# PSUM bank placement of the final RMS norm's two column-sum groups (LastSums and LastNorm)

A Trainium2 kernel in raw Bass, reviewed for correctness before it was run.

## The reference

~~~python
import math
import jax
import jax.numpy as jnp
from jax import lax
import numpy as np
D_MODEL = 1024
BATCH = 1
SEQ = 256
DEPTH = 2
DEC_BATCH = 8
DEC_SEQ = 1
PAST_LEN = 2048
PAGE_SIZE = 128
F32 = jnp.float32
EPS = 1e-6
CHUNK = 128
N_EVEN = (DEPTH + 1) // 2
N_ODD = DEPTH // 2
D_FF = 2816
SSD_D_INNER = 2 * D_MODEL
SSD_HEAD_DIM = 64
SSD_HEADS = SSD_D_INNER // SSD_HEAD_DIM
SSD_GROUPS = 4
SSD_D_STATE = 128
SSD_CONV = 4
SSD_CONV_CH = SSD_D_INNER + 2 * SSD_GROUPS * SSD_D_STATE
RET_HEADS = 4
RET_QK = D_MODEL
RET_V = 2 * D_MODEL
RET_DK = RET_QK // RET_HEADS
RET_DV = RET_V // RET_HEADS
ROPE_BASE = 10000.0
AB_SIZES = (SSD_D_INNER, SSD_CONV_CH, SSD_HEADS, RET_QK, RET_QK, RET_V, RET_V)
IN_AB = sum(AB_SIZES)
M_HEADS = 4
M_QK = D_MODEL // 2
M_V = D_MODEL
M_DK = M_QK // M_HEADS
M_DV = M_V // M_HEADS
C_SIZES = (M_QK, M_QK, M_V, M_HEADS, M_HEADS, M_V)
IN_C = sum(C_SIZES)
MEM_LEN = 256
X_HEADS = 4
X_HEAD_DIM = D_MODEL // X_HEADS
kernel_name = 'hybrid_ssd_retention_mlstm_macaron_step'
def _split(a, sizes):
    return jnp.split(a, np.cumsum(sizes)[:-1].tolist(), axis=-1)
def _to_chunks(a, c):
    b, l = a.shape[:2]
    return jnp.moveaxis(a.reshape(b, l // c, c, *a.shape[2:]), 1, 0)
def _from_chunks(a):
    n, b, c = a.shape[:3]
    return jnp.moveaxis(a, 0, 1).reshape(b, n * c, *a.shape[3:])
def group_rms(x, groups):
    shp = x.shape
    xf = x.astype(F32).reshape(*shp[:-1], groups, shp[-1] // groups)
    xf = xf * lax.rsqrt(jnp.mean(xf * xf, axis=-1, keepdims=True) + EPS)
    return xf.reshape(shp).astype(x.dtype)
def rmsnorm(x, g):
    return group_rms(x, 1) * g
def swiglu(x, w_in, w_out):
    g, u = jnp.split(x @ w_in, 2, axis=-1)
    return (jax.nn.silu(g) * u) @ w_out
def rotary(x, pos):
    half = x.shape[-1] // 2
    inv = jnp.exp(-math.log(ROPE_BASE) * jnp.arange(half, dtype=F32) / half)
    ang = pos.astype(F32)[:, None] * inv
    cos = jnp.cos(ang)[None, :, None, :]
    sin = jnp.sin(ang)[None, :, None, :]
    xf = x.astype(F32)
    x1, x2 = xf[..., :half], xf[..., half:]
    return jnp.concatenate([x1 * cos - x2 * sin, x1 * sin + x2 * cos], axis=-1).astype(x.dtype)
def causal_conv(u, buf, w, b):
    l = u.shape[1]
    full = jnp.concatenate([buf.astype(u.dtype), u], axis=1)
    out = b + sum(full[:, j:j + l] * w[j] for j in range(SSD_CONV))
    return out, full[:, l:]
def ssd_scan(x, dt, a, bm, cm, h0):
    bsz, l, nh, hp = x.shape
    g = SSD_GROUPS
    r = nh // g
    ns = bm.shape[-1]
    c = math.gcd(l, CHUNK)
    dt = dt.astype(F32)
    da = (dt * a.astype(F32)).reshape(bsz, l, g, r)
    xdt = x.astype(F32).reshape(bsz, l, g, r, hp) * dt.reshape(bsz, l, g, r)[..., None]
    mask = jnp.tril(jnp.ones((c, c), bool))[None, :, :, None, None]
    def step(h, inp):
        xc, dac, bc, cc = inp
        cs = jnp.cumsum(dac, axis=1)
        seg = cs[:, :, None] - cs[:, None, :]
        decay = jnp.exp(jnp.where(mask, seg, -jnp.inf))
        att = jnp.einsum('btgn,bsgn->btsg', cc, bc)[..., None] * decay
        y = jnp.einsum('btsgr,bsgrp->btgrp', att, xc)
        y = y + jnp.einsum('btgn,bgrpn->btgrp', cc, h) * jnp.exp(cs)[..., None]
        last = cs[:, -1]
        w = jnp.exp(last[:, None] - cs)
        h = h * jnp.exp(last)[..., None, None] + jnp.einsum('bsgr,bsgrp,bsgn->bgrpn', w, xc, bc)
        return h, y
    h_init = h0.astype(F32).reshape(bsz, g, r, hp, ns)
    hT, ys = lax.scan(step, h_init, (_to_chunks(xdt, c), _to_chunks(da, c),
                                     _to_chunks(bm.astype(F32), c), _to_chunks(cm.astype(F32), c)))
    y = _from_chunks(ys).reshape(bsz, l, nh, hp)
    return y.astype(x.dtype), hT.reshape(bsz, nh, hp, ns).astype(h0.dtype)
def retention_scan(q, k, v, s0):
    bsz, l, nh, dk = q.shape
    c = math.gcd(l, CHUNK)
    lg = jnp.log1p(-jnp.exp2(-5.0 - jnp.arange(nh, dtype=F32)))
    idx = jnp.arange(c, dtype=F32)
    diff = idx[:, None] - idx[None, :]
    decay = jnp.exp(jnp.where((diff >= 0)[..., None], diff[..., None] * lg, -jnp.inf))
    inner = jnp.exp((idx[:, None] + 1.0) * lg)
    tail = jnp.exp((c - 1.0 - idx)[:, None] * lg)
    carry_decay = jnp.exp(c * lg)
    def step(s, inp):
        qc, kc, vc = inp
        att = jnp.einsum('bthd,bshd->btsh', qc, kc) * decay
        y = jnp.einsum('btsh,bshe->bthe', att, vc) + jnp.einsum('bthd,bhde->bthe', qc, s) * inner[:, :, None]
        s = s * carry_decay[:, None, None] + jnp.einsum('bshd,sh,bshe->bhde', kc, tail, vc)
        return s, y
    sT, ys = lax.scan(step, s0.astype(F32), (_to_chunks(q.astype(F32), c), _to_chunks(k.astype(F32), c),
                                            _to_chunks(v.astype(F32), c)))
    return _from_chunks(ys).astype(v.dtype), sT.astype(s0.dtype)
def mlstm_scan(q, k, v, i_pre, f_pre, c0, n0, m0):
    bsz, l, nh, dk = q.shape
    c = math.gcd(l, CHUNK)
    mask = jnp.tril(jnp.ones((c, c), bool))[None, :, :, None]
    logf = jax.nn.log_sigmoid(f_pre.astype(F32))
    def step(carry, inp):
        cmat, nvec, m = carry
        qc, kc, vc, ic, lfc = inp
        b = jnp.cumsum(lfc, axis=1)
        g = ic - b
        mt = b + jnp.maximum(m[:, None], lax.cummax(g, axis=1))
        w = jnp.exp(jnp.where(mask, g[:, None] + (b - mt)[:, :, None], -jnp.inf))
        a = jnp.einsum('bthd,bshd->btsh', qc, kc) * w
        inter = jnp.exp(b + m[:, None] - mt)
        num = jnp.einsum('btsh,bshe->bthe', a, vc) + jnp.einsum('bthd,bhde->bthe', qc, cmat) * inter[..., None]
        den = a.sum(axis=2) + jnp.einsum('bthd,bhd->bth', qc, nvec) * inter
        hc = num / jnp.maximum(jnp.abs(den), jnp.exp(-mt))[..., None]
        m_new = mt[:, -1]
        wl = jnp.exp(g + (b[:, -1] - m_new)[:, None])
        dp = jnp.exp(b[:, -1] + m - m_new)
        cmat = cmat * dp[..., None, None] + jnp.einsum('bsh,bshd,bshe->bhde', wl, kc, vc)
        nvec = nvec * dp[..., None] + jnp.einsum('bsh,bshd->bhd', wl, kc)
        return (cmat, nvec, m_new), hc
    init = (c0.astype(F32), n0.astype(F32), m0.astype(F32))
    (cT, nT, mT), hs = lax.scan(step, init, (_to_chunks(q.astype(F32), c), _to_chunks(k.astype(F32), c),
                                             _to_chunks(v.astype(F32), c), _to_chunks(i_pre.astype(F32), c),
                                             _to_chunks(logf, c)))
    return (_from_chunks(hs).astype(v.dtype), cT.astype(c0.dtype), nT.astype(n0.dtype), mT.astype(m0.dtype))
def mixer_ab(h, pos, conv_buf, ssm_h, ret_s, w_in, conv_w, conv_b, dt_bias, a_log, d_skip, ssd_norm, w_out):
    bsz, l, _ = h.shape
    z, xbc, dt_raw, rq, rk, rv, rg = _split(h @ w_in, AB_SIZES)
    xbc, conv_buf = causal_conv(xbc, conv_buf, conv_w, conv_b)
    xbc = jax.nn.silu(xbc)
    xs, bm, cm = _split(xbc, (SSD_D_INNER, SSD_GROUPS * SSD_D_STATE, SSD_GROUPS * SSD_D_STATE))
    xs = xs.reshape(bsz, l, SSD_HEADS, SSD_HEAD_DIM)
    dt = jax.nn.softplus((dt_raw + dt_bias).astype(F32))
    a = -jnp.exp(a_log.astype(F32))
    y, ssm_h = ssd_scan(xs, dt, a, bm.reshape(bsz, l, SSD_GROUPS, SSD_D_STATE),
                        cm.reshape(bsz, l, SSD_GROUPS, SSD_D_STATE), ssm_h)
    y = (y + xs * d_skip[:, None]).reshape(bsz, l, SSD_D_INNER) * jax.nn.silu(z)
    y = group_rms(y, SSD_GROUPS) * ssd_norm
    q = rotary(rq.reshape(bsz, l, RET_HEADS, RET_DK), pos)
    k = rotary(rk.reshape(bsz, l, RET_HEADS, RET_DK), pos) * (RET_DK ** -0.5)
    v = rv.reshape(bsz, l, RET_HEADS, RET_DV)
    r, ret_s = retention_scan(q, k, v, ret_s)
    r = jax.nn.silu(rg) * group_rms(r.reshape(bsz, l, RET_V), RET_HEADS)
    return jnp.concatenate([y, r], axis=-1) @ w_out, conv_buf, ssm_h, ret_s
def mixer_c(h, c0, n0, m0, w_in, i_bias, f_bias, norm_g, w_out):
    bsz, l, _ = h.shape
    q, k, v, ig, fg, o = _split(h @ w_in, C_SIZES)
    q = q.reshape(bsz, l, M_HEADS, M_DK)
    k = k.reshape(bsz, l, M_HEADS, M_DK) * (M_DK ** -0.5)
    v = v.reshape(bsz, l, M_HEADS, M_DV)
    hh, c0, n0, m0 = mlstm_scan(q, k, v, ig + i_bias, fg + f_bias, c0, n0, m0)
    hh = group_rms(hh.reshape(bsz, l, M_V), M_HEADS) * norm_g
    return (jax.nn.sigmoid(o) * hh) @ w_out, c0, n0, m0
def mem_kv(mem, norm_g, w_kv):
    bsz = mem.shape[0]
    k, v = jnp.split(rmsnorm(mem, norm_g) @ w_kv, 2, axis=-1)
    return (k.reshape(bsz, MEM_LEN, X_HEADS, X_HEAD_DIM), v.reshape(bsz, MEM_LEN, X_HEADS, X_HEAD_DIM))
def cross_attn(h, k, v, w_q, w_o):
    bsz, l, _ = h.shape
    q = (h @ w_q).reshape(bsz, l, X_HEADS, X_HEAD_DIM)
    s = jnp.einsum('blhd,bmhd->bhlm', q, k.astype(q.dtype)).astype(F32) * (X_HEAD_DIM ** -0.5)
    p = jax.nn.softmax(s, axis=-1).astype(h.dtype)
    o = jnp.einsum('bhlm,bmhd->blhd', p, v.astype(h.dtype)).reshape(bsz, l, D_MODEL)
    return o @ w_o
def trunk(x, pos, mem_k, mem_v, conv_buf, ssm_h, ret_s, mc, mn, mm, p):
    conv_new, ssm_new, ret_new, mc_new, mn_new, mm_new = [], [], [], [], [], []
    for layer in range(DEPTH):
        x = x + 0.5 * swiglu(rmsnorm(x, p['norm_ffn1'][layer]), p['w_ffn1_in'][layer], p['w_ffn1_out'][layer])
        hn = rmsnorm(x, p['norm_mix'][layer])
        e = layer // 2
        if layer % 2 == 0:
            out, cb, sh, rs = mixer_ab(hn, pos, conv_buf[e], ssm_h[e], ret_s[e], p['w_in_ab'][e],
                                       p['ssd_conv_w'][e], p['ssd_conv_b'][e], p['ssd_dt_bias'][e],
                                       p['ssd_a_log'][e], p['ssd_d'][e], p['ssd_norm'][e], p['w_out_ab'][e])
            conv_new.append(cb)
            ssm_new.append(sh)
            ret_new.append(rs)
        else:
            out, c1, n1, m1 = mixer_c(hn, mc[e], mn[e], mm[e], p['w_in_c'][e], p['mlstm_i_bias'][e],
                                      p['mlstm_f_bias'][e], p['mlstm_norm'][e], p['w_out_c'][e])
            mc_new.append(c1)
            mn_new.append(n1)
            mm_new.append(m1)
        x = x + out
        x = x + cross_attn(rmsnorm(x, p['norm_xattn'][layer]), mem_k[layer], mem_v[layer],
                           p['w_xq'][layer], p['w_xo'][layer])
        x = x + 0.5 * swiglu(rmsnorm(x, p['norm_ffn2'][layer]), p['w_ffn2_in'][layer], p['w_ffn2_out'][layer])
    return (rmsnorm(x, p['norm_final']), jnp.stack(conv_new), jnp.stack(ssm_new), jnp.stack(ret_new),
            jnp.stack(mc_new), jnp.stack(mn_new), jnp.stack(mm_new))
def setup_inputs(seed: int = 0) -> dict:
    key = jax.random.key(seed)
    keys = iter(jax.random.split(key, 48))
    def nrm(shape, scale):
        return jax.random.normal(next(keys), shape, F32) * scale
    def gain(shape):
        return 1.0 + nrm(shape, 0.02)
    dt0 = jnp.exp(jax.random.uniform(next(keys), (N_EVEN, SSD_HEADS), F32,
                                     minval=math.log(1e-3), maxval=math.log(1e-1)))
    return {
        'x_prompt': nrm((BATCH, SEQ, D_MODEL), 1.0),
        'x_sample': nrm((DEC_BATCH, DEC_SEQ, D_MODEL), 1.0),
        'cache_mem_k': nrm((DEPTH, DEC_BATCH, MEM_LEN, X_HEADS, X_HEAD_DIM), 1.0),
        'cache_mem_v': nrm((DEPTH, DEC_BATCH, MEM_LEN, X_HEADS, X_HEAD_DIM), 1.0),
        'state_conv': nrm((N_EVEN, DEC_BATCH, SSD_CONV - 1, SSD_CONV_CH), 1.0),
        'state_ssm': nrm((N_EVEN, DEC_BATCH, SSD_HEADS, SSD_HEAD_DIM, SSD_D_STATE), 0.3),
        'state_ret': nrm((N_EVEN, DEC_BATCH, RET_HEADS, RET_DK, RET_DV), 1.0),
        'state_mlstm_c': nrm((N_ODD, DEC_BATCH, M_HEADS, M_DK, M_DV), 0.3),
        'state_mlstm_n': nrm((N_ODD, DEC_BATCH, M_HEADS, M_DK), 0.3),
        'state_mlstm_m': nrm((N_ODD, DEC_BATCH, M_HEADS), 1.0),
        'mem_prompt': nrm((BATCH, MEM_LEN, D_MODEL), 1.0),
        'norm_ffn1': gain((DEPTH, D_MODEL)),
        'w_ffn1_in': nrm((DEPTH, D_MODEL, 2 * D_FF), D_MODEL ** -0.5),
        'w_ffn1_out': nrm((DEPTH, D_FF, D_MODEL), D_FF ** -0.5),
        'norm_mix': gain((DEPTH, D_MODEL)),
        'w_in_ab': nrm((N_EVEN, D_MODEL, IN_AB), D_MODEL ** -0.5),
        'ssd_conv_w': nrm((N_EVEN, SSD_CONV, SSD_CONV_CH), SSD_CONV ** -0.5),
        'ssd_conv_b': nrm((N_EVEN, SSD_CONV_CH), 0.02),
        'ssd_dt_bias': dt0 + jnp.log(-jnp.expm1(-dt0)),
        'ssd_a_log': jnp.log(jax.random.uniform(next(keys), (N_EVEN, SSD_HEADS), F32, minval=1.0, maxval=16.0)),
        'ssd_d': 1.0 + nrm((N_EVEN, SSD_HEADS), 0.1),
        'ssd_norm': gain((N_EVEN, SSD_D_INNER)),
        'w_out_ab': nrm((N_EVEN, SSD_D_INNER + RET_V, D_MODEL), (SSD_D_INNER + RET_V) ** -0.5),
        'w_in_c': nrm((N_ODD, D_MODEL, IN_C), D_MODEL ** -0.5),
        'mlstm_i_bias': nrm((N_ODD, M_HEADS), 0.5),
        'mlstm_f_bias': jnp.linspace(3.0, 6.0, M_HEADS, dtype=F32)[None] + nrm((N_ODD, M_HEADS), 0.1),
        'mlstm_norm': gain((N_ODD, M_V)),
        'w_out_c': nrm((N_ODD, M_V, D_MODEL), M_V ** -0.5),
        'norm_xattn': gain((DEPTH, D_MODEL)),
        'norm_mem': gain((DEPTH, D_MODEL)),
        'w_xq': nrm((DEPTH, D_MODEL, D_MODEL), D_MODEL ** -0.5),
        'w_xkv': nrm((DEPTH, D_MODEL, 2 * D_MODEL), D_MODEL ** -0.5),
        'w_xo': nrm((DEPTH, D_MODEL, D_MODEL), D_MODEL ** -0.5),
        'norm_ffn2': gain((DEPTH, D_MODEL)),
        'w_ffn2_in': nrm((DEPTH, D_MODEL, 2 * D_FF), D_MODEL ** -0.5),
        'w_ffn2_out': nrm((DEPTH, D_FF, D_MODEL), D_FF ** -0.5),
        'norm_final': gain((D_MODEL,)),
    }
def reference(x_prompt, x_sample, cache_mem_k, cache_mem_v, state_conv, state_ssm, state_ret,
              state_mlstm_c, state_mlstm_n, state_mlstm_m, mem_prompt,
              norm_ffn1, w_ffn1_in, w_ffn1_out, norm_mix, w_in_ab, ssd_conv_w, ssd_conv_b,
              ssd_dt_bias, ssd_a_log, ssd_d, ssd_norm, w_out_ab, w_in_c, mlstm_i_bias, mlstm_f_bias,
              mlstm_norm, w_out_c, norm_xattn, norm_mem, w_xq, w_xkv, w_xo, norm_ffn2, w_ffn2_in,
              w_ffn2_out, norm_final):
    p = dict(norm_ffn1=norm_ffn1, w_ffn1_in=w_ffn1_in, w_ffn1_out=w_ffn1_out, norm_mix=norm_mix,
             w_in_ab=w_in_ab, ssd_conv_w=ssd_conv_w, ssd_conv_b=ssd_conv_b, ssd_dt_bias=ssd_dt_bias,
             ssd_a_log=ssd_a_log, ssd_d=ssd_d, ssd_norm=ssd_norm, w_out_ab=w_out_ab, w_in_c=w_in_c,
             mlstm_i_bias=mlstm_i_bias, mlstm_f_bias=mlstm_f_bias, mlstm_norm=mlstm_norm, w_out_c=w_out_c,
             norm_xattn=norm_xattn, w_xq=w_xq, w_xo=w_xo, norm_ffn2=norm_ffn2, w_ffn2_in=w_ffn2_in,
             w_ffn2_out=w_ffn2_out, norm_final=norm_final)
    dt = x_prompt.dtype
    kv = [mem_kv(mem_prompt, norm_mem[layer], w_xkv[layer]) for layer in range(DEPTH)]
    mem_k_prompt = jnp.stack([pair[0] for pair in kv])
    mem_v_prompt = jnp.stack([pair[1] for pair in kv])
    (y_prompt, conv_p, ssm_p, ret_p, mc_p, mn_p, mm_p) = trunk(
        x_prompt, jnp.arange(SEQ), mem_k_prompt, mem_v_prompt,
        jnp.zeros((N_EVEN, BATCH, SSD_CONV - 1, SSD_CONV_CH), dt),
        jnp.zeros((N_EVEN, BATCH, SSD_HEADS, SSD_HEAD_DIM, SSD_D_STATE), dt),
        jnp.zeros((N_EVEN, BATCH, RET_HEADS, RET_DK, RET_DV), dt),
        jnp.zeros((N_ODD, BATCH, M_HEADS, M_DK, M_DV), dt),
        jnp.zeros((N_ODD, BATCH, M_HEADS, M_DK), dt),
        jnp.zeros((N_ODD, BATCH, M_HEADS), dt), p)
    (y_sample, conv_s, ssm_s, ret_s, mc_s, mn_s, mm_s) = trunk(
        x_sample, PAST_LEN + jnp.arange(DEC_SEQ), cache_mem_k, cache_mem_v,
        state_conv, state_ssm, state_ret, state_mlstm_c, state_mlstm_n, state_mlstm_m, p)
    return (y_prompt, y_sample, mem_k_prompt, mem_v_prompt, conv_p, conv_s, ssm_p, ssm_s,
            ret_p, ret_s, mc_p, mc_s, mn_p, mn_s, mm_p, mm_s)
_drawn_inputs = setup_inputs
def setup_inputs(seed=0):
    import zlib
    import numpy as np
    out = dict(_drawn_inputs(seed))
    spreads = {}
    factors = {'ssd_norm': 2.702,
     'mlstm_norm': 31.429,
     'norm_xattn': 8.0,
     'norm_mem': 2.848,
     'norm_ffn2': 5.152,
     'norm_final': 2.68}
    for name, (base, spread) in spreads.items():
        noise = np.random.default_rng([zlib.crc32(name.encode()), seed]).standard_normal(out[name].shape)
        drawn = base * np.exp(spread * noise) if base else spread * noise
        out[name] = jnp.asarray(drawn.astype(out[name].dtype))
    for name, factor in factors.items():
        out[name] = (out[name] * factor).astype(out[name].dtype)
    return out
~~~

## The kernel before

This version failed with a data race:

~~~text
PsumBankConflict: PSUM bank conflict (core 0): PE WRITE(psum) and the earlier DVE READ(psum) both use PSUM bank 0, partitions 0-31, and nothing orders them: the earlier instruction is DVE instruction #2252 and engine PE is only synchronized with DVE instructions through #2250. Two engines may not access one 2048-byte PSUM bank within the same 32-partition quadrant at the same time, reads included and whether or not their bytes overlap (here partitions 0-7 on DVE and 0-127 on PE): the bank is one single-ported RAM per partition and the hardware does not arbitrate. On trn2 the NEFF runs to completion and NRT reports TRAINIUM_NC_ERROR_TYPE_PSUM_COLLISION (NRT_EXEC_COMPLETED_WITH_ERR, code 1004), a colliding read can return corrupted data and a colliding Activation or DVE write is mostly dropped; measured for every pairing of a PE write, an Activation read or write and a DVE read or write in one block, clean across quadrants and across banks. Order the two with a semaphore wait, or put them on different banks. (neuron-cc's scheduler fences such pairs, in a pass concourse does not run; Tile serializes the accesses to each PSUM bank.)
[cut]
~~~

Parts that the change does not touch are left out, as marked.

~~~python
from contextlib import ExitStack
import numpy as np
import concourse.bass as bass
from concourse import mybir
F32 = mybir.dt.float32
F32R = mybir.dt.float32r
ALU = mybir.AluOpType
ACT = mybir.ActivationFunctionType
AX = mybir.AxisListType.X
P = 128
D = 1024
KD = D // P
NP = 256
NS = 8
T = NP + NS
FF = 2816
KF = FF // P
EPS = 1e-6
SSD_HEADS, SSD_P, SSD_G, SSD_N = 32, 64, 4, 128
SSD_IN = SSD_HEADS * SSD_P
CONV_CH = SSD_IN + 2 * SSD_G * SSD_N
CT = CONV_CH // P
RH, RDK, RDV = 4, 256, 512
MH, MDK, MDV = 4, 128, 256
XH, XD, MEM = 4, 256, 256
SLOTS = 4
CHUNK = 2048
LEAD = 2
def build(nc, A, O):
    with ExitStack() as ctx:
        sem_of = lambda name: ctx.enter_context(nc.semaphore(name))
# ... lines 32 to 46 left out
        ident = place("ident", [P, P])
        ones = place("ones", [P, P])
        g1 = place("g1", [P, 112])
        g2 = place("g2", [P, 120])
# ... lines 51 to 65 left out
        rstdm = place("rstdm", [P, 1, T])
        xt = place("xt", [P, 3, T])
        gate_at = top[0]
        sg = place("sg", [P, 2, T])
# ... lines 70 to 72 left out
        REG = top[0]
        psum = ctx.enter_context(nc.psum_tensor("psum", [P, 8, 512], F32))
        SSB = 4
# ... lines 76 to 106 left out
        stores = {"sp": 0, "pool": 0}
        tot = dict(nx=0, xq=0, xacc=0, chunk=0, use=0, ffn=0, gate=0, stores=0, sq=0, grp=0, app=0, xt=0, tp=0)
        def link(eng, which, ins):
            count[which] += 1
# ... lines 111 to 373 left out
        class Stat(Stage):
# ... lines 375 to 380 left out
            def act(S, e):
                for t in range(S.groups * S.g):
# ... lines 383 to 387 left out
                    if t % S.g == S.g - 1:
                        G = t // S.g
                        e.wait_ge(ss_done, S.q0 + t + 1)
                        nc.scalar.activation(S.out[:, G, 0:S.n], psum[:, SSB, 0:S.n], ACT.Sqrt, scale=1.0 / (S.g * P), bias=eps).then_inc(sd_done, 1)
            def pe(S, e):
                for t in range(S.groups * S.g):
                    G = S.g0 + t // S.g
# ... lines 395 to 398 left out
                    e.wait_ge(sq_ready, S.q0 + t + 1)
                    e.matmul(psum[:, SSB, 0:S.n], ones[:, :], sq[:, t % 2, 0:S.n], start=t % S.g == 0,
                             stop=t % S.g == S.g - 1).then_inc(ss_done, 1)
            def dve(S, e):
# ... lines 403 to 405 left out
        class Apply(Stage):
            def __init__(S, src, groups, g, rs, gcol, hi, lo, n=T, wait=None, out=None, groups_done=None):
                S.src, S.g, S.rs, S.gcol, S.hi, S.lo, S.n, S.tiles = src, g, rs, gcol, hi, lo, n, groups * g
                S.a0, S.x0, S.rgrp, S.wait, S.out = tot["app"], tot["xt"], tot["grp"] if groups_done is None else groups_done, wait, out
                if out is None:
                    tot["app"] += S.tiles
                    tot["xt"] += S.tiles
                stages.append(S)
            def scale(S, e, t):
                G = t // S.g
                if S.out is not None:
                    dst = S.out[:, t, 0:S.n]
                else:
                    if S.a0 + t >= 3:
                        e.wait_ge(xn_ready, S.a0 + t - 2)
                    dst = xt[:, (S.x0 + t) % 3, 0:S.n]
                if S.gcol is None:
                    return e.tensor_tensor(dst, S.src[:, t, 0:S.n], S.rs[:, G, 0:S.n], ALU.mult)
                return e.scalar_tensor_tensor(out=dst, in0=S.src[:, t, 0:S.n], scalar=g1[:, S.gcol + t:S.gcol + t + 1],
                                              in1=S.rs[:, G, 0:S.n], op0=ALU.mult, op1=ALU.mult)
            def sub(S, e, t):
                e.wait_ge(xh_done, S.a0 + t + 1)
                e.tensor_tensor(S.lo[:, t, 0:S.n], xt[:, (S.x0 + t) % 3, 0:S.n], S.hi[:, t, 0:S.n].bitcast(F32),
                                ALU.subtract).then_inc(xn_ready, 1)
            def dve(S, e):
# ... lines 431 to 443 left out
            def act(S, e):
                if S.out is not None:
                    return
                for t in range(S.tiles):
                    e.wait_ge(xt_done, S.x0 + t + 1)
                    nc.scalar.activation(S.hi[:, t, 0:S.n], xt[:, (S.x0 + t) % 3, 0:S.n], ACT.Copy).then_inc(xh_done, 1)
        def xn_wait():
            target = tot["app"]
            return lambda e: e.wait_ge(xn_ready, target)
        class XStat(Stage):
# ... lines 454 to 456 left out
            def pe(S, e):
                e.wait_ge(acc_done, S.acc)
                e.matmul(psum[:, 5, 0:T], ones[:, :], acc[:, 0, :], start=True, stop=False)
                e.matmul(psum[:, 5, 0:T], ones[:, :], acc[:, 1, :], start=False, stop=True).then_inc(xss_done, 1)
            def dve(S, e):
                e.wait_ge(xsd_done, S.n)
# ... lines 463 to 511 left out
        CONSTS = 16 * 3
# ... lines 513 to 524 left out
        class Head(Stage):
# ... lines 526 to 531 left out
            def pool(S, e):
# ... lines 533 to 535 left out
                e.memset(eps, EPS)
                e.memset(ones[:, :], 1.0).then_inc(ones_set, 1)
                e.dma_start(p1[80:88, :], A["norm_final"].rearrange("(t p) -> t p", p=P)).then_inc(p_in, 16)
                e.dma_start(p1[88:104, :], A["ssd_norm"].rearrange("l (t p) -> (l t) p", p=P)).then_inc(p_in, 16)
# ... lines 540 to 640 left out
        class Gains(Stage):
# ... lines 642 to 646 left out
            def dve(S, e):
                S.t(e)
        items = [([(p1[:, :], 112, P, 0)], lambda e, bank, par: mv(e, par, g1[:, 16:112], bank[:, 16:112])),
                 ([(p2[:, :], 120, P, 0)], lambda e, bank, par: mv(e, par, g2[:, :], bank[:, 0:120]))]
        gains_turn = behind(lambda: (Turn(items, ready=lambda e: (e.wait_ge(p_in, 80), e.wait_ge(gains_in, 64))), Gains()))
        sel_done = sem_of("sel_done")
# ... lines 653 to 741 left out
        SB = 5
# ... lines 743 to 748 left out
        def mixer_ab():
            W = A["w_in_ab"][0]
# ... lines 751 to 764 left out
            AR = 6
            at_ = place("at", [P, AR, 384], at=R2 + 26624)
            nscT = place("nscT", [P, 2, 32], at=R2 + 38912)
            XW = 8
# ... lines 769 to 787 left out
            hist_turn = behind(lambda: Turn([([(crow[:, t * P:(t + 1) * P], 24, P, (t - t0) * 24) for t in range(t0, t0 + 12)],
                   lambda e, bank, par, t0=t0: mv(e, par, hist[:, t0:t0 + 12, :], bank[:, 0:288].rearrange("p (t q) -> p t q", t=12)))
                  for t0 in (0, 12)], ready=at_least(conv_in, 16)))
            hist_ready = turned()
# ... lines 792 to 851 left out
            ut_turn = [behind(lambda: Turn([([(utail[:, t, :], P, 11, (t - t0) * P) for t in range(t0, t0 + 4)],
                       lambda e, bank, par, t0=t0: mv(e, par, ctok[:, t0 * P:(t0 + 4) * P], bank[0:11, :]))], ready=at_least(conv_own, t0 // 2 + 2)))
                       for t0 in range(0, CT, 4)]
            ct_ready = turned()
            pick = place("pick", [96, 32], F32R, at=R2 + 38784)
            srow = place("srow", [1, 96], at=R2 + 39168)
            class SmallNumbers(Stage):
                def pe(S, e):
                    e.wait_ge(small_in, 48)
                    for c in range(2):
                        e.matmul(psum[0:32, 5, c:c + 1], srow[0:1, 32 * c:32 * c + 32], ones[0:1, 0:1], start=True, stop=True)
                    for q in range(2):
                        m = e.matmul(psum[64 * q:64 * q + 64, 5, 2:18], ones[0:1, 0:64], srow[0:1, 64 + q:96:2], start=True, stop=True)
                    m.then_inc(d_in, 1)
                def dve(S, e):
# ... lines 867 to 917 left out
            class Rows(Stage):
# ... lines 919 to 922 left out
                def dve(S, e):
# ... lines 924 to 932 left out
                    for b in range(2):
                        s = slice(b * P, (b + 1) * P)
                        link(e, "dve", e.tensor_tensor_scan(rw[:, 4, s], ones[0:32, :], rw[:, 3, s], 0.0, ALU.mult, ALU.add))
                    c = lambda j: cols[0:32, j:j + 1]
                    link(e, "dve", e.tensor_scalar(rw[:, 5, 0:P], rw[:, 4, 0:P], rw[:, 4, P - 1:P], None, ALU.subtract))
# ... lines 938 to 964 left out
            items.append(([(v, 32, P, j * 32) for j, v in enumerate(srcs)],
                          lambda e, bank, par: mv(e, par, scT[:, :, :], bank[:, 0:224].rearrange("p (j h) -> p j h", j=7))))
            tm_turn = behind(lambda: Turn(items, ready=at_least(rows_done, 1)))
            sc_ready = turned()
# ... lines 969 to 998 left out
            class SSDStart(Stage):
                def pe(S, e):
                    tm_ready(e)
                    e.wait_ge(xbc_ready, 13)
                    for g in range(4):
                        if g == 3:
                            e.wait_ge(dte_ready, 1)
                        B, C = xbc[:, 16 + g, :], xbc[:, 20 + g, :]
# ... lines 1007 to 1046 left out
            HG = 4
# ... lines 1048 to 1083 left out
            TURNS = (0, 2, 1, 3)
# ... lines 1085 to 1154 left out
            LQ = Linear(W, 4, KD, 2, by_cols(W, 5152), (xnh, xnl), dve=rotary(qf, 0, lambda: LQ), per=3,
                        hooks={0: [ConvEnd(), Rows()], 1: [TurnX(9)], 2: tm_turn + [RowsThree(False)], 3: [SSDRows()]})
            LK = Linear(W, 4, KD, 2, by_cols(W, 6176), (xnh, xnl), dve=rotary(kf, 2, lambda: LK), per=3,
# ... lines 1158 to 1177 left out
            BC = place("BC", [40, 2, 512], F32R, at=norm_at)
# ... lines 1179 to 1184 left out
            for t in range(0, 16, 2):
                items.append(([(vf[:, t + q // 2, (q % 2) * P:(q % 2 + 1) * P], P, P, (q % 2) * 256 + (q // 2) * P) for q in range(4)],
                              lambda e, bank, par, t=t: mv(e, par, v_tm[:, :, t * P:(t + 2) * P], bank.rearrange("p (b n) -> p b n", b=2))))
            for h in range(4):
                def ev(e, bank, par, h=h):
                    for b in range(2):
                        ins = mv(e, par, k_tm[:, b, h * 256:(h + 1) * 256], bank[:, b * 256:(b + 1) * 256], scale=tail[:, 2 * h + b:2 * h + b + 1])
                    return ins
                items.append(([(kf[:, 2 * h + q // 2, (q % 2) * P:(q % 2 + 1) * P], P, P, (q % 2) * 256 + (q // 2) * P) for q in range(4)], ev))
# ... lines 1194 to 1356 left out
            N_RET = NS * RH
            QC = 0
# ... lines 1359 to 1377 left out
            class RetStart(Stage):
                def pe(S, e):
                    e.wait_ge(qk_made, 1)
                    e.wait_ge(hy_done, 8 * (2 * NS - 1))
                    for d in range(2):
                        m = e.matmul(psum[:, 5, QC:QC + 32], ones[:, :], qks[:, d:8:2, :], start=d == 0, stop=d == 1)
                    m.then_inc(qk_sum, 1)
                    e.wait_ge(rows_lo, v_rows_ready)
# ... lines 1386 to 1547 left out
            class RetSplit(Stage):
                def pe(S, e):
                    e.wait_ge(ret_tail, 3)
                    for t in range(4):
                        m = e.matmul(psum[:, 4, 0:RH * NS], ones[:, :], heads(sqs)[:, :, t, :], start=t == 0, stop=t == 3)
                    m.then_inc(ret_tail, 1)
                def dve(S, e):
# ... lines 1555 to 1637 left out
        X = {n: sem_of("x_" + n) for n in ("mem_in", "score", "nmax", "exp", "prob", "pv", "oh", "ol", "qb", "kused", "smax", "sexp", "sprob",
                                           "spv", "soh", "sol", "qh", "ql", "pm", "ost", "spo")}
        KR = 8
# ... lines 1641 to 1643 left out
        def cross_buffers():
            R = REG
# ... lines 1646 to 1673 left out
        def cross(layer):
            B = type("B", (), xbuf)
            lc = layer
            region_free = evicted()
            W = A["w_xkv"][layer]
# ... lines 1679 to 1696 left out
            mem_turn = behind(lambda: Turn([([(B.mtok[:, q % 2, (k + q // 2) * P:(k + q // 2 + 1) * P], P, P, q * P) for q in range(4)],
                lambda e, bank, par, k=k: mv(e, par, B.mT[:, k:k + 2, :], bank.rearrange("p (k n) -> p k n", k=2))) for k in range(0, KD, 2)],
                ready=at_least(X["mem_in"], 16 * (layer + 1))))
            mt = turned()
# ... lines 1701 to 1714 left out
            class SampleScores(Stage):
                def __init__(S, b):
                    S.b = b
                    S.bank = 4 + 2 * (b % 2)
                def pool(S, e):
                    for u in (2 * S.b, 2 * S.b + 1):
# ... lines 1721 to 1723 left out
                def pe(S, e):
# ... lines 1725 to 1729 left out
                    for q in range(2):
                        m = spread40(e, psum[:, S.bank + q, :], b, B.qr[0:40, q * 512:(q + 1) * 512])
                    m.then_inc(X["qb"], 1)
                def dve(S, e):
                    b = S.b
                    e.wait_ge(X["qb"], NS * lc + b + 1)
                    for m_ in range(2):
                        u = 2 * b + m_
                        e.wait_ge(kc_in[u % KR], 16 * (2 * NS // KR * lc + u // KR + 1))
                        for h in range(XH):
                            k = B.kc[u // 4 % 2][:, u % 4, h * XD:(h + 1) * XD]
                            ins = e.tensor_tensor_reduce(k, k, psum[:, S.bank + h // 2, (h % 2) * XD:(h % 2 + 1) * XD], XD ** -0.5, 0.0,
                                                         ALU.mult, ALU.add, B.sc[:, m_, b * XH + h:b * XH + h + 1])
                        ins.then_inc(X["kused"], 1)
            units = [SampleScores(b) for b in range(NS)]
            score_turn = behind(lambda: Turn([([(B.sc[:, m_, :], P, 32, m_ * P) for m_ in range(2)],
                lambda e, bank, par: mv(e, par, B.ps_[:, :], bank[0:32, 0:MEM]))], ready=at_least(X["kused"], 2 * NS * (lc + 1))))
            s_ready = turned()
            Linear(W, 4, KD, 2, by_cols(W, 0), (B.mh, B.ml), kwise=tot["app"] - KD, dve=copy_out(B.Kf, n=MEM), cols=MEM,
# ... lines 1749 to 1752 left out
            k_turn = behind(lambda: Turn([([(B.Kf[:, k0 + q, b * P:(b + 1) * P], P, P, q * P) for q in range(4)],
                lambda e, bank, par, b=b, k0=k0: mv(e, par, B.Kt[:, b, k0 * P:(k0 + 4) * P], bank)) for b in range(2) for k0 in (0, 4)], ready=k_out))
            kt_ready = turned()
            class SampleSoftmax(Stage):
# ... lines 1757 to 1767 left out
            prob_turn = behind(lambda: Turn([([(B.ps_[:, m_ * P:(m_ + 1) * P], 32, P, m_ * 32) for m_ in range(2)],
                lambda e, bank, par: mv(e, par, B.pTs[:, :], bank[:, 0:64]))], ready=at_least(X["sprob"], lc + 1)))
            ps_ready = turned()
            class MaskProbs(Stage):
# ... lines 1772 to 1873 left out
            def p_turn(h0):
                return behind(lambda: Turn([([(B.pp[:, 2 * h + lb, m * P:(m + 1) * P], P, P, m * 256 + lb * P) for m in range(2) for lb in range(2)],
                    lambda e, bank, par, h=h: mv(e, par, B.pT[:, h, :], bank)) for h in (h0, h0 + 1)], ready=at_least(X["prob"], 8 * lc + 2 * h0 + 4)))
            p_turns = [p_turn(0), p_turn(2)]
            pt_ready = turned()
# ... lines 1879 to 1902 left out
            SV, SP_, SC = [SampleValues(b) for b in range(NS)], [SplitValues(b) for b in range(NS)], [Scores(h) for h in range(XH)]
            LV = Linear(W, 4, KD, 2, by_cols(W, D), (B.mh, B.ml), dve=v_out, cols=256, turned=True, early=True,
# ... lines 1905 to 1922 left out
        def mixer_c():
            W = A["w_in_c"][0]
            R = REG
            NB = 9
# ... lines 1927 to 1960 left out
            S_ = {n: s for n, (s, _) in zip(names, steps_over)}
# ... lines 1962 to 1970 left out
            PAIRS = MH * NS // 2
# ... lines 1972 to 2000 left out
            class PromptGates(Stage):
                def dve(S, e):
# ... lines 2003 to 2007 left out
                    c = slice(0, NP)
                    go(e.tensor_tensor_scan(gr[:, 4, 0:P], ones[0:4, :], gr[:, 3, 0:P], 0.0, ALU.mult, ALU.add))
                    go(e.tensor_tensor_scan(gr[:, 4, P:NP], ones[0:4, :], gr[:, 3, P:NP], gr[:, 4, P - 1:P], ALU.mult, ALU.add))
                    go(e.tensor_tensor(gr[:, 5, c], gr[:, 0, c], gr[:, 4, c], ALU.subtract))
                    go(e.tensor_tensor_scan(gr[:, 2, c], gr[:, 5, c], gr[:, 5, c], 0.0, ALU.max, ALU.max))
# ... lines 2013 to 2120 left out
            class SampleSums(Stage):
                def pe(S, e):
                    need(e, "qn", 1)
                    need(e, "qkm", 4)
                    on(e.matmul(psum[:, 4, 0:64], ones[:, :], qn[:, :, :, :].rearrange("p j b h -> p (j b h)"), start=True, stop=True), "dns")
                def dve(S, e):
                    go = lambda ins: link(e, "dve", ins)
# ... lines 2128 to 2185 left out
            class Values(Stage):
                def __init__(S, h, before):
                    S.h, S.before = h, before
                def pe(S, e):
                    h = S.h
                    need(e, "att", h + 1)
                    S.before(e)
                    e.matmul(psum[:, 4, 0:NP], ones[:, :], ee[:, h, 0:NP], start=True, stop=False)
                    on(e.matmul(psum[:, 4, P:NP], ones[:, :], ee[:, h, NP:384], start=False, stop=True), "den")
                    need(e, "vt", h + 1)
                    for i in range(2):
# ... lines 2197 to 2331 left out
            class ColsNorm(Stage):
                def pe(S, e):
                    need(e, "tail", 5)
                    for i in range(2):
                        m = e.matmul(psum[:, 4, 0:32], ones[:, :], sqs[:, i:8:2, :], start=i == 0, stop=i == 1)
                    on(m, "tail")
                def dve(S, e):
                    go = lambda ins: link(e, "dve", ins)
                    go(e.tensor_tensor(vs, vs, g1[:, G_M:G_M + 8].unsqueeze(2).to_broadcast([P, 8, NS]), ALU.mult))
                    need(e, "tail", 6)
                    on(e.tensor_scalar(rss[:, :, :], psum[:, 4, 0:32].rearrange("p (h b) -> p h b", h=MH), 1.0 / MDV, EPS, ALU.mult, ALU.add), "tail")
                    need(e, "tail", 8)
                    go(e.reciprocal(rss[:, :, :], rss[:, :, :]))
                    go(e.tensor_tensor(vs4, vs4, rss[:, :, :].unsqueeze(2).to_broadcast([P, MH, 2, NS]), ALU.mult))
                def act(S, e):
                    need(e, "tail", 7)
                    on(nc.scalar.activation(rss[:, :, :], rss[:, :, :], ACT.Sqrt), "tail")
                    nc.scalar.activation(cols[:, 58:59], ones[:, 0:1], ACT.Sigmoid)
            class ColsSplit(Stage):
                def __init__(S, last):
                    S.t, S.n, S.gates = (slice(6, 8), 11, 4) if last else (slice(0, 6), 8, 3)
                def dve(S, e):
                    c = S.t
                    e.wait_ge(gate_ready, q_gate + S.gates)
                    on(e.tensor_tensor(vs[:, c, :], vs[:, c, :], so[:, c, NP:T], ALU.mult), "tail")
                    need(e, "tail", S.n + 2)
                    on(e.tensor_tensor(ol[:, c, NP:T], vs[:, c, :], oh[:, c, NP:T].bitcast(F32), ALU.subtract), "tail")
                def act(S, e):
                    need(e, "tail", S.n + 1)
                    on(nc.scalar.activation(oh[:, S.t, NP:T], vs[:, S.t, :], ACT.Copy), "tail")
            class Hold(Stage):
                def __init__(S, wait):
                    S.wait = wait
                def pe(S, e):
                    S.wait(e)
            def open_gate(e, l, par, use):
                d = so[:, 2 * l:2 * l + 2, :]
                e.wait_ge(gate_scaled, l + (q_gate + 1))
                nc.scalar.activation(d, d, ACT.Sigmoid).then_inc(gate_ready, 1)
            def scale_gate(e, l, par, use):
                e.tensor_tensor(so[:, 2 * l:2 * l + 2, :], psum[:, 2 * par:2 * par + 2, 0:T], rstd_two, ALU.mult).then_inc(gate_scaled, 1)
                e.wait_ge(gate_scaled, l + (q_gate + 1))
                nc.vector.memset(cols[:, 59:60], 0.0).then_inc(bank_free, 1)
            q_gate = tot["gate"]
            tot["gate"] += 4
            turns = behind(lambda: Turn([([(nrow[:, :], 32, P, 0)], lambda e, bank, par: mv(e, par, nT[:, :, :], bank[:, 0:32].rearrange("p (b h) -> p b h", b=NS))),
                                         ([(src, 4, P, j * 4) for j, src in enumerate((gr[:, 5, 0:P], gr[:, 5, P:NP], gr[:, 1, 0:P], gr[:, 1, P:NP]))],
                                          lambda e, bank, par: mv(e, par, gcs[:, :, :], bank[:, 0:16].rearrange("p (j h) -> p j h", j=4)))],
                                        ready=all_of(at_least(n_in, 16), needs("wl", 1))))
            turns_out = turned()
            Linear(W, 1, KD, 1, gate_parts, (xnh, xnl), kwise=tot["app"] - KD, ahead={0: behind(XStat)}, dve=gates)
            gates_out = evicted()
            Linear(W, 2, KD, 2, by_cols(W, 0), (xnh, xnl), dve=scaled_out(q), mid={0: [PromptGates()], 1: [SampleGates()]}, hooks={1: turns})
            k_use = tot["use"]
            Linear(W, 2, KD, 2, by_cols(W, 512), (xnh, xnl), dve=scaled_out(k, MDK ** -0.5),
                   mid={0: [SampleFactors()], 1: [Scores(0)]}, hooks={1: [MaskQ(), Scores(1), TurnK(0)]})
            v_use = tot["use"]
            g0 = tot["grp"]
            stats, norms, splits = [], [], []
            for h in range(MH):
                t2 = slice(2 * h, 2 * h + 2)
                stats.append(behind(lambda: Stat(v[:, t2, :], 1, 2, rstd4[:, h:h + 1, :], lambda e, t, h=h: need(e, "hh", h + 1) if t == 0 else None, n=NP)))
            stats_out = at_least(sd_done, g0 + 4)
            for h in range(MH):
                t2 = slice(2 * h, 2 * h + 2)
                norms.append(behind(lambda: Apply(v[:, t2, :], 1, 2, rstd4[:, h:h + 1, :], G_M + 2 * h, None, None, n=NP, out=v[:, t2, :], groups_done=g0 + h + 1)))
            v_split = tot["app"]
            for h in range(MH):
                t2 = slice(2 * h, 2 * h + 2)
                splits.append(behind(lambda: Apply(v[:, t2, :], 2, 1, so[:, t2, :], None, oh[:, t2, :], ol[:, t2, :], n=NP, wait=at_least(gate_ready, q_gate + h + 1),
                                                   groups_done=g0 + h + 1)))
            v_rows = [RowsV(0, needs("kt", 2)), RowsV(1, needs("cnew", 2)), RowsV(2, needs("cnew", 4)), RowsV(3, needs("cnew", 7))]
            val = [Values(0, needs("qn", 2)), Values(1, needs("stc", 1)), Values(2, at_least(sd_done, g0 + 1)), Values(3, at_least(sd_done, g0 + 2))]
            state = [State(0, needs("rden", 1)), State(1, needs("nt", 2)), State(2, needs("rden", 3)), State(3, needs("rden", 4))]
            rows_first = {2: at_least(rows_lo, v_rows[1].r0 + 1), 4: at_least(rows_lo, v_rows[2].r0 + 1), 7: at_least(rows_lo, v_rows[3].r0 + 1)}
            RD, UP = [Read(p) for p in range(PAIRS)], [Update(p, rows_first.get(p)) for p in range(PAIRS)]
            hold = [Hold(needs("stc", 2)), Hold(needs("stc", 3)), Hold(needs("stc", 4)), Hold(at_least(sd_done, g0 + 3))]
            slots = [
                [SampleN(), Scores(2), RD[0]],
                [Scores(3), TurnK(1), RD[1], SampleSums()],
                [v_rows[0], TurnV(0), RD[2]],
                [UP[0], val[0], RD[3]],
                [state[0], UP[1], TurnV(1), RD[4]],
                [v_rows[1], UP[2], val[1], RD[5]],
                [RowsN(), UP[3], TurnV(2), v_rows[2], state[1], RD[6], hold[0]] + stats[0] + [UP[4]],
                [val[2], UP[5], RD[7], RD[8]] + norms[0],
                [UP[6], state[2], TurnV(3), v_rows[3], RD[9], hold[1]] + stats[1] + [UP[7]],
                [val[3], UP[8], RD[10], RD[11]] + norms[1],
                [UP[9], state[3], RD[12], hold[2]] + stats[2],
                [UP[10], RD[13], RD[14]] + norms[2] + splits[0] + [UP[11]],
                [hold[3]] + stats[3] + [RD[15], UP[12], RowsOut()],
                norms[3] + [UP[13], ColsOut()] + splits[1],
                [UP[14], ColsNorm()] + splits[2] + [ColsSplit(False)],
                [UP[15]]]
            Linear(W, 4, KD, 2, by_cols(W, 1024), (xnh, xnl), dve=scaled_out(v), mid={c: slots[2 * c] for c in range(4)}, hooks={c: slots[2 * c + 1] for c in range(4)})
            Linear(W, 4, KD, 2, by_cols(W, 2056), (xnh, xnl), act=open_gate, dve=scale_gate, mid={c: slots[8 + 2 * c] for c in range(4)},
                   hooks={c: slots[9 + 2 * c] + (splits[3] + [ColsSplit(True)] if c == 3 else []) for c in range(4)})
            Wo = A["w_out_c"][0]
            EarlyKeys(1, lambda e: [e.wait_ge(c, n + m) for c, n, m in zip(cout, base, moved)] and None)
            residual(Wo, 4, KD, 2, by_cols(Wo, 0), (oh, ol), 1.0, G_X + 8, ready=needs("tail", 11), kwise=v_split, kready={6: needs("tail", 14)})
        y_at = H_at + 2 * KF * T * 4
        yT = place("yT", [P, KD, T], at=y_at)
        ytok = place("ytok", [P, 2, D], at=y_at + 8448)
        ystok = place("ystok", [NS, D], at=y_at + 8448 + 8192)
        rstdc = place("rstdc", [P, 4], at=y_at + 8448 + 12288)
        rstdp = place("rstdp", [P, 4], at=y_at + 8448 + 12320)
        y_scaled = sem_of("y_scaled")
        y_bank = lambda part, half: (4 + half, 6 + half, 1 + 2 * half)[part]
        def scale_y(t):
            if t == KD - 1:
                nc.scalar.activation(xt[:, 0, :], x[:, t, :], ACT.Square).then_inc(y_scaled, 1)
            nc.scalar.activation(yT[:, t, :], x[:, t, :], ACT.Copy, scale=g1[:, G_FIN + t:G_FIN + t + 1]).then_inc(y_scaled, 1)
        class TurnY(Stage):
            def __init__(S, t):
                S.t = t
            def pe(S, e):
                t, c = S.t, slice(S.t % 4 * P, (S.t % 4 + 1) * P)
                e.wait_ge(y_scaled, t + 1 + (t == KD - 1))
                for b in range(2):
                    e.transpose(psum[:, y_bank(b, t // 4), c], yT[:, t, b * P:(b + 1) * P], ident[:, :])
                e.transpose(psum[0:NS, y_bank(2, t // 4), c], yT[:, t, NP:T], ident[:, :]).then_inc(tp_done, 1)
        class RootTable(Stage):
            def act(S, e):
                nc.scalar.activation(cols[:, 58:59], ones[:, 0:1], ACT.Sqrt)
        LAST = ((0, slice(0, P)), (1, slice(P, NP)), (2, slice(NP, T)))
        class LastNorm(Stage):
            def __init__(S):
                S.n, S.acc, S.bank = tot["nx"], tot["xacc"], 2 * (tot["use"] % 2)
            def dve(S, e):
                e.wait_ge(xss_done, S.n + 1)
                e.scalar_tensor_tensor(out=rstdc[:, 0:2], in0=psum[:, S.bank, 8:10], scalar=1.0 / D, in1=rstdp[:, 0:2], op0=ALU.mult, op1=ALU.add)
                e.scalar_tensor_tensor(out=rstdc[0:NS, 2:3], in0=psum[0:NS, S.bank, 10:11], scalar=1.0 / D, in1=rstdp[0:NS, 2:3], op0=ALU.mult,
                                       op1=ALU.add).then_inc(y_scaled, 1)
                e.wait_ge(xsd_done, S.n)
                e.reciprocal(rstdc[:, 0:2], rstdc[:, 0:2])
                e.reciprocal(rstdc[0:NS, 2:3], rstdc[0:NS, 2:3]).then_inc(xrs_done, 1)
                e.wait_ge(xrs_done, S.n)
            def act(S, e):
                e.wait_ge(y_scaled, KD + 2)
                nc.scalar.activation(rstdc[:, 0:2], rstdc[:, 0:2], ACT.Sqrt)
                nc.scalar.activation(rstdc[0:NS, 2:3], rstdc[0:NS, 2:3], ACT.Sqrt).then_inc(xsd_done, 1)
        class LastSums(Stage):
            def __init__(S, norm):
                S.norm = norm
            def pe(S, e):
                S = S.norm
                e.wait_ge(acc_done, S.acc - 1)
                for b, s in LAST:
                    o = psum[0:s.stop - s.start, S.bank, b:b + 1]
                    e.matmul(o, acc[:, 0, s], ones[:, 0:1], start=True, stop=False)
                    m = e.matmul(o, acc[:, 1, s], ones[:, 0:1], start=False, stop=True)
                m.then_inc(xss_done, 1)
                e.wait_ge(y_scaled, KD)
                for b, s in LAST:
                    m = e.matmul(psum[0:s.stop - s.start, S.bank, 8 + b:9 + b], xt[:, 0, s], ones[:, 0:1], start=True, stop=True)
                m.then_inc(xss_done, 1)
            def dve(S, e):
                S = S.norm
                e.wait_ge(xss_done, S.n)
                e.tensor_scalar(rstdp[:, 0:2], psum[:, S.bank, 0:2], 1.0 / D, EPS, ALU.mult, ALU.add)
                link(e, "dve", e.tensor_scalar(rstdp[0:NS, 2:3], psum[0:NS, S.bank, 2:3], 1.0 / D, EPS, ALU.mult, ALU.add))
        class Final(Stage):
            def __init__(S):
                S.n, S.t0 = tot["nx"], tot["tp"]
                stages.append(S)
            def act(S, e):
                e.wait_ge(tp_done, S.t0 + KD)
                e.wait_ge(xrs_done, S.n)
                for half in range(2):
                    nc.scalar.activation(ytok[:, 0, half * 512:(half + 1) * 512], psum[:, y_bank(0, half), :], ACT.Copy, scale=rstdc[:, 0:1]).then_inc(tpa, 1)
                nc.scalar.activation(ystok[:, 0:512], psum[0:NS, y_bank(2, 0), :], ACT.Copy, scale=rstdc[0:NS, 2:3]).then_inc(tpa, 1)
                e.wait_ge(tpa, (S.t0 + 1) // 2 + 2)
                e.dma_start(O[0][0, 0:P, :], ytok[:, 0, :]).then_inc(stored["sp"], 16)
            def dve(S, e):
                e.wait_ge(tp_done, S.t0 + KD)
                for half in range(2):
                    e.tensor_scalar(ytok[:, 1, half * 512:(half + 1) * 512], psum[:, y_bank(1, half), :], rstdc[:, 1:2], None, ALU.mult).then_inc(tpd, 1)
                e.tensor_scalar(ystok[:, 512:1024], psum[0:NS, y_bank(2, 1), :], rstdc[0:NS, 2:3], None, ALU.mult).then_inc(tpd, 1)
            def sp(S, e):
                a, d = (S.t0 + 1) // 2, S.t0 // 2
                for half in range(2):
                    c = slice(half * 512, (half + 1) * 512)
                    e.wait_ge(tpd, d + half + 1)
                    store(e, "sp", O[0][0, P:NP, c], ytok[:, 1, c])
                e.wait_ge(tpa, a + 3)
                e.wait_ge(tpd, d + 3)
                store(e, "sp", O[1].rearrange("b o d -> (b o) d"), ystok[:, :])
        for layer in range(2):
            last = layer == 1
            ffn(layer, A["w_ffn1_in"][layer], A["w_ffn1_out"][layer], G_MIX + 8 * layer, first=layer == 0)
            (mixer_ab if layer == 0 else mixer_c)()
            cross(layer)
            ffn(layer, A["w_ffn2_in"][layer], A["w_ffn2_out"][layer], None if last else G_FFN1 + 8, final=scale_y if last else None,
                turns={2 * t + 3: [TurnY(t)] + ([RootTable()] if t == 5 else []) for t in range(KD - 1)} if last else {})
        last_norm = LastNorm()
        stages.append(LastSums(last_norm))
        stages.append(TurnY(KD - 1))
        stages.append(last_norm)
        Final()
        block = ctx.enter_context(nc.Block())
        @block.tensor
        def _(pe):
            for s in stages:
                s.pe(pe)
        @block.scalar
        def _(act):
            for s in stages:
                s.act(act)
        @block.vector
        def _(dve):
            for s in stages:
                s.dve(dve)
        @block.gpsimd
        def _(pool):
            for s in stages:
                s.pool(pool)
        @block.sync
        def _(sp):
            for s in stages:
                s.sp(sp)
            for q in stored:
                if q == "sp":
                    stores[q] += 16
                if stores[q]:
                    assert q == "sp" or stores[q] == tot["stores"]
                    sp.wait_ge(stored[q], stores[q])
OUTS = [(1, NP, D), (NS, 1, D), (2, 1, MEM, XH, XD), (2, 1, MEM, XH, XD), (1, 1, 3, CONV_CH), (1, NS, 3, CONV_CH),
        (1, 1, SSD_HEADS, SSD_P, SSD_N), (1, NS, SSD_HEADS, SSD_P, SSD_N), (1, 1, RH, RDK, RDV), (1, NS, RH, RDK, RDV),
        (1, 1, MH, MDK, MDV), (1, NS, MH, MDK, MDV), (1, 1, MH, MDK), (1, NS, MH, MDK), (1, 1, MH), (1, NS, MH)]
PAST_LEN = 2048
def constants():
    s, t = np.arange(P)[:, None], np.arange(P)[None, :]
    upper = (s <= t).astype(np.float32)
    mask = np.concatenate([upper, np.ones((P, P), np.float32), upper], 1)
    half = RDK // 2
    inv = np.exp(np.float32(-np.log(10000.0)) * np.arange(half, dtype=np.float32) / np.float32(half)).astype(np.float32)
    pos = np.concatenate([np.arange(NP), np.full(NS, PAST_LEN)]).astype(np.float32)
    ang = (inv[:, None] * pos[None, :]).astype(np.float64)
    c, sn = np.cos(ang), np.sin(ang)
    rot = np.stack([c, sn, c * RDK ** -0.5, sn * RDK ** -0.5], 1).astype(np.float32)
    lg = np.log1p(-np.exp2(-5.0 - np.arange(RH)))
    diff = np.arange(NP)[None, :] - np.arange(P)[:, None]
    dtab = np.stack([np.where(diff >= 0, np.exp(np.maximum(diff, 0) * g), 0.0) for g in lg], 1).astype(np.float32)
    end = np.stack([np.exp((NP - 1 - b * P - np.arange(P)) * g) for g in lg for b in range(2)], 1).astype(np.float32)
    return {"c_ident": np.eye(P, dtype=np.float32), "c_mask": mask, "c_rot": rot, "c_dtab": dtab, "c_tail": end}
def kernel(**inputs):
    import concourse.bacc as bacc
    from concourse.bass_utils import run_bass_kernel_spmd
    nc = bacc.Bacc("TRN2", target_bir_lowering=False, num_devices=1)
    arrays, A = {}, {}
    for name, a in {**inputs, **constants()}.items():
        a = np.ascontiguousarray(a)
        arrays[f"in_{name}"] = a
        A[name] = nc.dram_tensor(f"in_{name}", a.shape, mybir.dt.from_np(a.dtype), kind="ExternalInput").ap()
    O = [nc.dram_tensor(f"out_{i}", shape, F32, kind="ExternalOutput").ap() for i, shape in enumerate(OUTS)]
    build(nc, A, O)
    r = run_bass_kernel_spmd(nc, [arrays], core_ids=[0])
    return tuple(r.results[0][f"out_{i}"] for i in range(len(OUTS)))
~~~

## The change

The closing RMS norm is computed in two pieces, so that most of the sum of squares is ready before the last feature tile of x arrives. The partial sum over the first seven tiles is taken from `acc`, and the square of tile 7 comes separately through `xt[:, 0, :]`. The change puts the second group of sums in the other bank of the pair, `2 - S.bank`, so that PE can write it while DVE still reads the first group. The DVE reads in `LastNorm` move to the same bank.

~~~diff
--- before.py
+++ after.py
@@ -2458,10 +2458,10 @@
             def __init__(S):
                 S.n, S.acc, S.bank = tot["nx"], tot["xacc"], 2 * (tot["use"] % 2)
             def dve(S, e):
                 e.wait_ge(xss_done, S.n + 1)
-                e.scalar_tensor_tensor(out=rstdc[:, 0:2], in0=psum[:, S.bank, 8:10], scalar=1.0 / D, in1=rstdp[:, 0:2], op0=ALU.mult, op1=ALU.add)
-                e.scalar_tensor_tensor(out=rstdc[0:NS, 2:3], in0=psum[0:NS, S.bank, 10:11], scalar=1.0 / D, in1=rstdp[0:NS, 2:3], op0=ALU.mult,
+                e.scalar_tensor_tensor(out=rstdc[:, 0:2], in0=psum[:, 2 - S.bank, 8:10], scalar=1.0 / D, in1=rstdp[:, 0:2], op0=ALU.mult, op1=ALU.add)
+                e.scalar_tensor_tensor(out=rstdc[0:NS, 2:3], in0=psum[0:NS, 2 - S.bank, 10:11], scalar=1.0 / D, in1=rstdp[0:NS, 2:3], op0=ALU.mult,
                                        op1=ALU.add).then_inc(y_scaled, 1)
                 e.wait_ge(xsd_done, S.n)
                 e.reciprocal(rstdc[:, 0:2], rstdc[:, 0:2])
                 e.reciprocal(rstdc[0:NS, 2:3], rstdc[0:NS, 2:3]).then_inc(xrs_done, 1)
@@ -2482,9 +2482,9 @@
                     m = e.matmul(o, acc[:, 1, s], ones[:, 0:1], start=False, stop=True)
                 m.then_inc(xss_done, 1)
                 e.wait_ge(y_scaled, KD)
                 for b, s in LAST:
-                    m = e.matmul(psum[0:s.stop - s.start, S.bank, 8 + b:9 + b], xt[:, 0, s], ones[:, 0:1], start=True, stop=True)
+                    m = e.matmul(psum[0:s.stop - s.start, 2 - S.bank, 8 + b:9 + b], xt[:, 0, s], ones[:, 0:1], start=True, stop=True)
                 m.then_inc(xss_done, 1)
             def dve(S, e):
                 S = S.norm
                 e.wait_ge(xss_done, S.n)
~~~

## The check

The check is the build for the chip, then a run in the instruction-level simulator with its race detector on. The run must end, and the outputs must be finite and agree with the reference within bounds. The ways it can end:

A. it passes
B. a data race: two accesses to the same memory (SBUF, PSUM or DRAM) that nothing orders, a PSUM bank conflict among them
C. a semaphore race: a wait that different increments can meet, or an increment or clear that is not ordered with a wait and can change what the wait sees
D. deadlock or hang: instructions wait on each other for ever, whether the build finds the cycle, the simulator stops, or the run times out
E. NaN or inf turns up in an output or on the way
F. wrong values: finite, but they differ from the reference by more than the check allows
G. a read of memory that was never written or still holds another tile's data, or an access out of bounds
H. the build refuses the kernel: no space, an operand or instruction that the hardware rules do not allow, or a check of the builder such as low-precision accumulation
I. the chip stops the program with an error

## The review, before the run

**The bank that conflicted.** The reported DVE read covers partitions 0-7 of bank 0. It matches `psum[0:NS, S.bank, 2:3]` in `LastSums.dve`, so `S.bank` is 0 and `tot["use"]` is even. The second sums now go to bank 2, and both reads in `LastNorm.dve` follow. No stale `S.bank, 8:` index remains.

**Who used bank 2 before.** The last Linear use has odd parity, so its result sits in bank 2, and DVE evacuates it into `x[:, 7]`. PE waits on `e.wait_ge(y_scaled, KD)` before the second sums. The eighth increment is ACT's Square of `x[:, 7]`, which needs that evacuation. The earlier message says PE was synchronized with DVE through #2250. The two `rstdp` reads are evidently #2251 and #2252, so every earlier DVE read of bank 2 is covered.

**Other banks.**
- `TurnY(7)` writes banks 5, 7 and 3, so DVE's read of bank 2 meets no PE write.
- `Final` reads banks 4, 5 and 1 on ACT and 6, 7 and 3 on DVE, all after `tp_done`.

**PSUM contents.** Columns 8 and 9 are written on 128 partitions and column 10 on 8, which is exactly what DVE reads. Each second-group matmul has `start=True, stop=True`, so clearing written-bits in bank 2 costs nothing. The first group's data stays in bank 0.

**xss_done, xsd_done, xrs_done.** The first sums bring `xss_done` to `S.n` and the second to `S.n + 1`, both from PE in order. DVE waits for the same two values. `xsd_done` and `xrs_done` get one increment each against waits of `S.n`.

**rstdp and rstdc.** `link` on the second `tensor_scalar` covers both `rstdp` writes. The second `scalar_tensor_tensor` signals ACT, and the in-place square root and reciprocals are chained.

**y_scaled: the place to trust least.** Its increments are:
- ACT makes seven for tiles 0 to 6, then the Square of tile 7 makes 8, and the Copy into `yT[:, 7]` makes 9.
- DVE adds one more at the end of the second `scalar_tensor_tensor` in `LastNorm`, for a total of 10.

`TurnY(7)` waits for `t + 1 + (t == KD - 1)`, which is 9, and takes it to mean that the Copy is done.

DVE's increment waits only on `xss_done` at `S.n + 1`. That comes from PE's second sums, which waited only for `y_scaled` at 8, the Square. Nothing makes DVE wait for the Copy. PE issues the second sums before `TurnY(7)`, so they do not depend on the Copy either.

So a legal order is Square (8), second sums, DVE's add (9), and PE passes the wait while the Copy is still writing `yT[:, 7]`. The wait for 9 can be met by ACT's Copy or by DVE's instruction, and these two increments are unordered.

In actual timing the Copy follows the Square directly, while the other path crosses PE and then DVE. The values would almost surely be right. A detector that goes by ordering rather than timing should still object. The earlier run stopped at the second sums, before this wait and increment, so it gives no evidence that they are clean. ACT's own wait for `KD + 2` is sound, since it needs all ten.

**Deadlock.** ACT's Square needs only x. PE then finishes the sums, DVE adds, ACT takes the root and DVE the reciprocal. There is no cycle.

**Numerics.** `rstdp` holds the sum over tiles 0 to 6 divided by D, plus EPS. The second step adds tile 7's share, then root and reciprocal follow. That matches the reference, provided the hidden final path leaves tile 7 out of `acc`, as `acc_done, S.acc - 1` suggests.

**Build.** Operand shapes are unchanged and only the bank index differs, so there is no new space or legality question.

Chances: A 30%, B 8%, C 53%, D 2%, E 1%, F 3%, G 2%, H 1%, I 0%.

Forecast: C

## The result

The version failed with a semaphore race.

~~~text
SemaphoreRace: DVE (I-16522) increments semaphore 190:y_scaled from 9 to 10 and is not ordered after PE (I-10473)'s wait for it >= 9, which can be met by Activation (I-12713) (incremented it to 9) and also by this update: on hardware the wait may pass after either.
~~~

## The repair

A later version passed the same check. Against the failing version:

~~~diff
--- before.py
+++ after.py
@@ -2455,25 +2455,25 @@
                 nc.scalar.activation(cols[:, 58:59], ones[:, 0:1], ACT.Sqrt)
         LAST = ((0, slice(0, P)), (1, slice(P, NP)), (2, slice(NP, T)))
         class LastNorm(Stage):
             def __init__(S):
                 S.n, S.acc, S.bank = tot["nx"], tot["xacc"], 2 * (tot["use"] % 2)
             def dve(S, e):
                 e.wait_ge(xss_done, S.n + 1)
                 e.scalar_tensor_tensor(out=rstdc[:, 0:2], in0=psum[:, 2 - S.bank, 8:10], scalar=1.0 / D, in1=rstdp[:, 0:2], op0=ALU.mult, op1=ALU.add)
                 e.scalar_tensor_tensor(out=rstdc[0:NS, 2:3], in0=psum[0:NS, 2 - S.bank, 10:11], scalar=1.0 / D, in1=rstdp[0:NS, 2:3], op0=ALU.mult,
-                                       op1=ALU.add).then_inc(y_scaled, 1)
+                                       op1=ALU.add).then_inc(xss_done, 1)
                 e.wait_ge(xsd_done, S.n)
                 e.reciprocal(rstdc[:, 0:2], rstdc[:, 0:2])
                 e.reciprocal(rstdc[0:NS, 2:3], rstdc[0:NS, 2:3]).then_inc(xrs_done, 1)
                 e.wait_ge(xrs_done, S.n)
             def act(S, e):
-                e.wait_ge(y_scaled, KD + 2)
+                e.wait_ge(xss_done, S.n + 2)
                 nc.scalar.activation(rstdc[:, 0:2], rstdc[:, 0:2], ACT.Sqrt)
                 nc.scalar.activation(rstdc[0:NS, 2:3], rstdc[0:NS, 2:3], ACT.Sqrt).then_inc(xsd_done, 1)
         class LastSums(Stage):
             def __init__(S, norm):
                 S.norm = norm
             def pe(S, e):
                 S = S.norm
                 e.wait_ge(acc_done, S.acc - 1)
                 for b, s in LAST:
~~~

## Which parts matter

Each of these was run through the same check:

- only the part of the repair at lines 2464 to 2464 (from `op1=ALU.add).then_inc(y_scaled, 1)`) of the failing version: deadlocked ("DeadlockException: Deadlock detected! / simulate(): machine quiescent with 9 timeline(s) still parked — deadlock: /   core 0 I-12715: parked on SemWait { wait: SyncWait { sync_type: semaphore, id: 190, ant_name: Some("y_scaled"), wait_mode: sem_ge_imm, wait_value: Some(10), wait_reg: None }, receive_overhead_ns: 8 }")
- only the part of the repair at lines 2470 to 2470 (from `e.wait_ge(y_scaled, KD + 2)`) of the failing version: failed with a semaphore race, as before

## Why

**The fault.** `y_scaled` is a tile counter for ACT, and DVE also adds to it in the tail of the kernel.
- `scale_y` makes one increment for each of tiles 0 to 6, which gives 7. For tile 7 its Square makes 8 and its Copy into `yT[:, 7, :]` makes 9.
- The second `scalar_tensor_tensor` in `LastNorm.dve` ends in `op1=ALU.add).then_inc(y_scaled, 1)`, for a total of 10.

PE waits in `TurnY(KD - 1)` with `e.wait_ge(y_scaled, t + 1 + (t == KD - 1))`, which is 7 + 1 + 1 = 9. That wait is meant to say that the Copy into `yT[:, 7, :]` is done. It says so only if ACT made all nine increments.

**Why DVE can be the ninth.** The stages are appended as `LastSums`, `TurnY(KD - 1)`, `last_norm`. In PE order, the second sums come first, after `e.wait_ge(y_scaled, KD)`, which the Square meets. They increment `xss_done`, and PE's wait for 9 comes after them in its program.

DVE's add waits for `xss_done` at `S.n + 1`, which those sums supply. So the add depends on the Square and on the sums. It depends neither on the Copy nor on anything PE does after its wait. The order Square (8), second sums, DVE's add (9), PE passes, Copy ends (10) is allowed.

The tool reports this ambiguity. In the simulated run ACT went to 9 and DVE from 9 to 10, but PE's wait for 9 "can be met by Activation (I-12713) (incremented it to 9) and also by this update".

**Where it came from.** The change under review moved only the bank index and touched no `y_scaled` line. The earlier version had the same wait and the same add, but it stopped at the bank conflict. Moving the second sums to `2 - S.bank` removed that conflict and let the run reach this fault. The passing version keeps that bank choice.

**The repair.** Two lines changed.
- The increment line moves DVE's signal to `xss_done`. This removes the race, because every increment of `y_scaled` then comes from ACT in program order and 9 can only mean the Copy.
- The wait line, `e.wait_ge(xss_done, S.n + 2)`, makes ACT listen for that signal in its new place.

The part runs confirm the division. With the increment line alone the race is gone and the run deadlocks. ACT's code order is the Copy, then the wait for `KD + 2` = 10, then the two Sqrt. Only nine increments of `y_scaled` remain, so no instruction can meet that wait, and I-12715 is parked on it with wait value 10. DVE's add stands before its own `e.wait_ge(xsd_done, S.n)`, so DVE has already signalled on `xss_done`. It then waits for ACT's second Sqrt, which ACT never reaches.

With the wait line alone the race stays, since DVE still adds to `y_scaled`. By the counts, ACT's wait for `S.n + 2` could not have been met either, but that run stopped at the race.

The repair is a cure and does not merely silence the check. DVE's new increment brings no ambiguity to `xss_done` among the waits of the two last stages, and the repaired version passed the check; the waits in `XStat` are partly in lines left out. DVE's waits for `S.n` and `S.n + 1` both stand before it on the same engine, and ACT's wait for `S.n + 2` needs all the increments.

**Not settled.** The calls of `scale_y` are in lines left out. That it runs once per tile is inferred from the counter values in the message. No run shows PE actually passing early or any output value going wrong.

## On a chip

Harm is possible on a chip. If DVE's add landed before the Copy finished, PE could transpose unfinished bytes of `yT[:, 7, :]`, and columns 896 to 1023 of `O[0]` and `O[1]` could be wrong with nothing in the code to raise an error. This rests on the code and on the Trainium skill's "Trainium Architecture — The Big Picture", which says that engines run in parallel and synchronise only through semaphores; how likely the order is was not measured.

## The review in hindsight

The forecast and the cause were both right. The deciding step was to list every increment of `y_scaled` by engine, and then to ask what DVE's add depends on: "Nothing makes DVE wait for the Copy. PE issues the second sums before `TurnY(7)`, so they do not depend on the Copy either." Noting that the earlier run stopped before this wait, and so gave no evidence about it, also mattered.

One claim had no figures behind it: "The values would almost surely be right." No durations were worked out. By the Trainium skill's "ScalarE: Activation LUTs", an ACTIVATE with one `[128,1]` pointer operand takes about 280 ns + 0.833 ns per element, so the Copy of 264 columns with its `g1` scale takes about 500 ns. The competing path is three one-column matmuls with their weight loads and then two tiny DVE operations; its time was not worked out, so the claim may well be true. The simulated run did have the Copy first, but nothing in the code enforces that order.

## What to carry to other kernels

When two engines increment one semaphore, list the increments by engine. For each wait below the total, check that no other engine's later increment can stand in for the one it means. Look for what orders such an increment after that wait, or after every increment that the wait counts on; where nothing does, consider another semaphore, and check every wait on that one in the same way. Move the increment and its waiter together, since moving only the increment deadlocked here. A fix that carries a run past its first failure exposes code that run never checked.
